# A change to a kernel

A Trainium2 kernel in Tile. Each change is traced through the code before it is run; then its result is given, and at the end why.

## The inputs

From the reference program:

~~~python
D_MODEL = 1024
BATCH = 1
SEQ = 256
DEPTH = 2
D_FF = 2816
DSA_HEADS = 4
DSA_HEAD_DIM = 128
IDX_HEADS = 8
IDX_DIM = 64
TOPK_MAX = 256
RWKV_HEADS = 8
RWKV_HEAD_DIM = 64
RWKV_WIDTH = RWKV_HEADS * RWKV_HEAD_DIM
DECAY_LORA = 64
AAA_LORA = 64
GATE_LORA = 128
RWKV_GN_EPS = 64e-5
DIFF_HEADS = 4
DIFF_QK_DIM = 64
DIFF_V_DIM = 2 * DIFF_QK_DIM
N_BRANCH = 3
BRANCH_WIDTH = 512
Q_BLOCK = 128
NORM_EPS = 1e-6
A_QKV = DSA_HEADS * DSA_HEAD_DIM
A_IQ = IDX_HEADS * IDX_DIM
DSA_SEGMENTS = (A_QKV, A_QKV, A_QKV, A_IQ, IDX_DIM, IDX_HEADS)
RWKV_SEGMENTS = (RWKV_WIDTH, RWKV_WIDTH, RWKV_WIDTH, DECAY_LORA, AAA_LORA, GATE_LORA)
DIFF_SEGMENTS = (DIFF_HEADS * 2 * DIFF_QK_DIM, DIFF_HEADS * 2 * DIFF_QK_DIM, DIFF_HEADS * DIFF_V_DIM)
GATE_COLS = N_BRANCH * D_MODEL
GROUP_SEGMENTS = (sum(DSA_SEGMENTS), sum(RWKV_SEGMENTS), sum(DIFF_SEGMENTS), GATE_COLS)
D_IN = sum(GROUP_SEGMENTS)
RWKV_STREAM = sum(RWKV_SEGMENTS)
kernel_name = 'hybrid_dsa_rwkv7_diffattn_block'
~~~

The reference program's inputs, by name, type and shape:

~~~text
x: float32 [1, 256, 1024]
ffn1_norm_pre: float32 [2, 1024]
ffn1_norm_post: float32 [2, 1024]
ffn1_w_gate: float32 [2, 1024, 2816]
ffn1_w_up: float32 [2, 1024, 2816]
ffn1_w_down: float32 [2, 2816, 1024]
mix_norm_pre: float32 [2, 1024]
mix_norm_post: float32 [2, 1024]
w_in: float32 [2, 1024, 8520]
rwkv_mu: float32 [2, 1792]
rwkv_w0: float32 [2, 512]
rwkv_w_up: float32 [2, 64, 512]
rwkv_a0: float32 [2, 512]
rwkv_a_up: float32 [2, 64, 512]
rwkv_g_up: float32 [2, 128, 512]
rwkv_k_k: float32 [2, 512]
rwkv_k_a: float32 [2, 512]
rwkv_r_k: float32 [2, 512]
rwkv_ln_w: float32 [2, 512]
rwkv_ln_b: float32 [2, 512]
diff_lambda_q1: float32 [2, 64]
diff_lambda_k1: float32 [2, 64]
diff_lambda_q2: float32 [2, 64]
diff_lambda_k2: float32 [2, 64]
diff_subln: float32 [2, 128]
w_branch: float32 [2, 3, 512, 1024]
w_out: float32 [2, 1024, 1024]
ffn2_norm_pre: float32 [2, 1024]
ffn2_norm_post: float32 [2, 1024]
ffn2_w_gate: float32 [2, 1024, 2816]
ffn2_w_up: float32 [2, 1024, 2816]
ffn2_w_down: float32 [2, 2816, 1024]
~~~

## The kernel

This version passes the check below. Parts that the changes do not touch are left out, as marked.

~~~python
import math
from contextlib import ExitStack, contextmanager
import numpy as np
import concourse.bass as bass
from concourse import mybir
F32 = mybir.dt.float32
F32R = mybir.dt.float32r
I32 = mybir.dt.int32
AF = mybir.ActivationFunctionType
OP = mybir.AluOpType
AX = mybir.AxisListType
D = 1024
T = 256
DEPTH = 2
FF = 2816
EPS = 1e-6
RING = 4
EXTRA = 7
WARM = 13, 6
LAG = 2
SHARE = 3
GN_EPS = 64e-5
CDEC = math.exp(-0.5)
C_Q, C_K, C_V, C_QI, C_KI = 0, 512, 1024, 1536, 2048
C_RW = 2120
C_DQ, C_DK, C_DV = 3912, 4424, 4936
C_G = 5448
NEG = -1.0e30
LOW = -3.0e38
USED = -3.4e38
class Block:
    def __init__(self, tc, ins, out, ctx):
        self.tc, self.nc, self.ins, self.out = tc, tc.nc, ins, out
        self.cst = self.pool(ctx, "cst")
        self.xp = self.pool(ctx, "xp")
        self.x = [None, None]
        self.hp = self.pool(ctx, "hp")
# ... lines 38 to 41 left out
        self.junk = self.pool(ctx, "junk", 2)
        self.sq = self.pool(ctx, "sq", 1)
        self.st = self.pool(ctx, "st", 4)
        self.dr = self.pool(ctx, "dr", 2, space=bass.MemoryType.DRAM)
        self.acc = self.pool(ctx, "acc", 3, space=bass.MemoryType.PSUM)
# ... lines 47 to 50 left out
        self.last = self.tr = self.dma = self.after_load = None
        self.first = ()
        self.consts = self.constants()
        next(self.consts)
    def pool(self, ctx, name, bufs=1, **kw):
        if "space" not in kw:
            kw["reuse_waits"] = "tile"
        return ctx.enter_context(self.tc.tile_pool(name=name, bufs=bufs, **kw))
    def pn(self):
        return self.tc.high_priority(offset=6000000)
    def p0(self):
        return self.tc.high_priority(offset=4000000)
    def pe(self):
        return self.tc.high_priority(offset=3000000)
    def p1(self):
        return self.tc.high_priority(offset=2000000)
    @contextmanager
    def behind(self, *ins):
        with ExitStack() as c:
            for i in ins:
                if i is not None:
                    c.enter_context(self.tc.issue_after(i.ins))
            yield
    def bank(self, pool, name="ps"):
        return pool.tile([128, 512], F32, name=name, tag="b")
    def wide(self):
        self.turn += 1
        return self.bank((self.acc, self.rwp)[self.turn % 2])
    def constants(self):
        nc, c = self.nc, self.cst
        def t(shape, name, dt=F32):
            return c.tile(shape, dt, name=name)
        jz = self.gbp.tile([128, D], F32, name="jf", tag="gb")
# ... lines 84 to 88 left out
        def cmp(name, op):
            m = t([128, 128], name)
            nc.vector.tensor_scalar(m, jf, 0.0, None, op0=op)
            return m
        with self.pn():
            self.ident = cmp("ident", OP.is_equal)
        self.one = t([128, 1], "one")
# ... lines 96 to 103 left out
        def blk(d, m):
            nc.gpsimd.memset(m, 1.0)
            v = m.rearrange("p (b c) -> p b c", c=d)
            nb = 128 // d
            nc.gpsimd.affine_select(out=v, in_=v, compare_op=OP.is_ge, fill=0.0, base=0,
                                    pattern=[[-d, nb], [0, d]], channel_multiplier=1)
            nc.gpsimd.affine_select(out=v, in_=v, compare_op=OP.is_ge, fill=0.0, base=d - 1,
                                    pattern=[[d, nb], [0, d]], channel_multiplier=-1)
            return m
# ... lines 113 to 122 left out
        ind4 = self.gbp.tile([128, D], F32, name="ind", tag="gb")[:4, :256].rearrange("p (j x) -> p j x", j=2)
# ... lines 124 to 132 left out
        def causal(name, keep, fill):
            m = t([128, 256], name)
            nc.gpsimd.memset(m, keep)
            nc.gpsimd.affine_select(out=m[:, 128:256], in_=m[:, 128:256], compare_op=OP.is_ge, fill=fill, base=0,
                                    pattern=[[-1, 128]], channel_multiplier=1)
            return m
        self.cmS = causal("cmS", 0.0, LOW)
    def keep_warm(self, n):
        with self.pn(), self.behind(self.tr):
            ps = self.bank(self.acc)
            for _ in range(n):
                self.nc.tensor.matmul(ps, self.zero[:, :128], self.zero, start=True, stop=True)
    def tick(self):
        for job in list(self.jobs):
            with self.p1(), self.behind(self.last):
                if next(job, job) is job:
                    self.jobs.remove(job)
    def drain(self, *jobs):
        while any(j in self.jobs for j in jobs):
            self.tick()
    def start(self, job):
        self.jobs.append(job)
        return job
    def load(self, src, k, n):
        raw = self.rawp.tile([128, 2048], F32, name="raw", tag="raw")
        r = raw[:, :k * n].rearrange("p (k n) -> p k n", n=n)
        with self.p0():
            cut = k if self.dma is not None else k // 2
            for a, b in ((0, cut), (cut, k)):
                if a < b:
                    self.dma = self.nc.sync.dma_start(r[:, a:b], src[a * 128:b * 128].rearrange("(k p) n -> p k n", p=128))
        if self.after_load is not None:
            f, self.after_load = self.after_load, None
            with self.behind(self.dma):
                f()
        return r
    def split(self, src, k, n, pool=None):
        pool = pool or self.ring
        hi = pool.tile([128, 1024], F32R, name="wh", tag="wh")[:, :k * n].rearrange("p (k n) -> p k n", n=n)
        lo = pool.tile([128, 1024], F32R, name="wl", tag="wl")[:, :k * n].rearrange("p (k n) -> p k n", n=n)
        with self.p0(), self.behind(*(self.first if self.last is None else ())):
            self.splits += 1
            pair = self.split_to(hi, lo, src, self.nc.gpsimd if self.share and self.splits % self.share == 0 else None)
        if self.last is None:
            self.first = pair
        return hi, lo
    def split_to(self, hi, lo, src, engine=None):
        return self.nc.scalar.copy(hi, src), (engine or self.nc.vector).tensor_sub(lo, src, hi.bitcast(F32))
    def mm3(self, ps, xh, xl, wh, wl, first, last, weights_stationary):
        mm = self.nc.tensor.matmul
        if weights_stationary:
            mm(ps, wh, xl, start=first, stop=False)
            mm(ps, wh, xh, start=False, stop=False)
            self.last = mm(ps, wl, xh, start=False, stop=last)
        else:
            mm(ps, xl, wh, start=first, stop=False)
            mm(ps, xh, wh, start=False, stop=False)
            self.last = mm(ps, xh, wl, start=False, stop=last)
    def run_skew(self, steps, head=0, tail=0):
        n = len(steps)
# ... lines 193 to 195 left out
        held = {}
        for j, (t, i) in enumerate(order):
            if self.later and (head and j == head - 1 or tail and j == len(order) - 1):
                self.later.pop(0)()
            if t == 0:
                wait = RING <= i < head or i >= n - tail
                held[i] = steps[i][0](self.extra if wait else self.ring)
            steps[i][1](t, held[i])
            self.tick()
    def steps_b(self, rows, n, ksteps, xk, psum, done=None):
        per = max(1, min(1024 // n, ksteps))
        steps, ps, raws = [], {}, {}
        nb = (n + 511) // 512
        def mk(k0):
            def ld(pool):
                if k0 % (2 * per) == 0:
                    kk = min(2 * per, ksteps - k0)
                    raws[0] = self.load(rows(k0, kk), kk, n)
                o = k0 % (2 * per)
                return self.split(raws[0][:, o:o + per, :], per, n, pool)
            def go(t, w):
                if k0 == 0:
                    ps[t] = [psum() for _ in range(nb)]
                for kk in range(per):
                    xh, xl = xk(k0 + kk, t)
                    for b in range(nb):
                        c0, c1 = b * 512, min(n, b * 512 + 512)
                        self.mm3(ps[t][b][:, :c1 - c0], xh, xl, w[0][:, kk, c0:c1], w[1][:, kk, c0:c1],
                                 k0 + kk == 0, k0 + kk == ksteps - 1, False)
                if k0 + per == ksteps and done is not None:
                    done(t, ps[t])
            return ld, go
        for k0 in range(0, ksteps, per):
            steps.append(mk(k0))
        return steps
    def load_a(self, w, c0, n):
        return self.load(w[:, c0:c0 + n], 8, n)
    def gemm_a(self, raw, n, ps):
        for j in range((n + 127) // 128):
            m = min(128, n - j * 128)
            wh, wl = self.split(raw[:, :, j * 128:j * 128 + m], 8, m)
            for k in range(8):
                self.mm3(ps[:m, j * 256:(j + 1) * 256], self.hh[:, k, :], self.hl[:, k, :],
                         wh[:, k, :], wl[:, k, :], k == 0, k == 7, True)
                if k % 8 == 7:
                    self.tick()
    def bcast(self, row, n, pool, tag, name):
        g = pool.tile([128, n], F32, name=name, tag=tag)
        with self.p0(), self.behind(self.dma):
            self.nc.sync.dma_start(g, bass.AP(tensor=row.tensor, offset=row.offset, ap=[[0, 128], [1, n]]))
        return g
    def rstd(self, parts, width):
        nc = self.nc
        ss = self.st.tile([128, 2], F32, name="ss")
        s = 1.0 / math.sqrt(width)
        for i, p in enumerate(parts):
            j = self.sq.tile([128, 512], mybir.dt.bfloat16, name="junk")
            nc.scalar.activation(j, p, AF.Square, scale=s, accum_out=ss[:, i:i + 1])
        r = self.st.tile([128, 1], F32, name="rstd")
        nc.vector.tensor_scalar(r, ss[:, 0:1], ss[:, 1:2], EPS, op0=OP.add, op1=OP.add)
        nc.gpsimd.tensor_tensor(r, r, self.mhalf[:, 0:1], op=OP.pow)
        return r
    def pre_norm(self, t):
# ... lines 259 to 261 left out
        if t == 0:
            ph, l = self.phases[0]
            self.gpre = self.bcast(self.ins[f"{ph}_norm_pre"][l], D, self.gbp, "gb", "gpre")
            self.new_h()
        else:
            self.phases.pop(0)
        g, xns = self.gpre, []
        with self.pn():
            xs = [self.x[t][:, h * 512:(h + 1) * 512] for h in range(2)]
            r = self.rstd(xs, D)
            for h in range(2):
                xn = self.junk.tile([128, 512], F32, name="xn")
                nc.vector.scalar_tensor_tensor(xn, xs[h], r, g[:, h * 512:(h + 1) * 512], op0=OP.mult, op1=OP.mult)
                xns.append(xn)
        def rest():
            with self.pn(), self.behind(self.last):
                for h in range(2):
                    ps = self.bank(self.atp).rearrange("p (k c) -> p k c", c=128)
                    for k in range(4):
                        self.tr = nc.tensor.transpose(ps[:, k, :], xns[h][:, k * 128:(k + 1) * 128], self.ident)
                    sl = (slice(None), slice(h * 4, h * 4 + 4), slice(t * 128, t * 128 + 128))
                    pair = self.split_to(self.hh[sl], self.hl[sl], ps)
                if self.last is None:
                    self.first = pair
        if self.last is None:
            rest()
        else:
            self.later.append(rest)
    def new_h(self):
        self.hh = self.hp.tile([128, 8, T], F32R, name="hh")
        self.hl = self.hp.tile([128, 8, T], F32R, name="hl")
    def hx(self, k, t):
        s = slice(t * 128, t * 128 + 128)
        return self.hh[:, k, s], self.hl[:, k, s]
    def post_norm(self, t, ps, g, factor):
        nc = self.nc
        with self.pn():
            r = self.rstd(ps, D)
            for h in range(2):
                s = slice(h * 512, h * 512 + 512)
                y = self.junk.tile([128, 512], F32, name="xn")
                nc.vector.scalar_tensor_tensor(y, ps[h], r, g[:, s], op0=OP.mult, op1=OP.mult)
                nc.vector.scalar_tensor_tensor(self.x[t][:, s], y, factor, self.x[t][:, s], op0=OP.mult, op1=OP.add)
                if not self.phases:
                    nc.sync.dma_start(self.out[0, t * 128:t * 128 + 128, s], self.x[t][:, s])
        self.pre_norm(t)
    def ffn(self, l, p, ctx):
        nc, ins = self.nc, self.ins
        wg, wu, wd = (ins[f"{p}_w_{n}"][l] for n in ("gate", "up", "down"))
        self.extra = self.pool(ctx, "extra", EXTRA)
        gp = self.pool(ctx, "gp")
        gh = [gp.tile([128, 2, T], F32R, name=f"gh{i}") for i in range(11)]
        gl = [gp.tile([128, 2, T], F32R, name=f"gl{i}") for i in range(11)]
        gate = {}
        def gate_done(t, ps):
            gate[t] = ps[0]
        def up_done(t, ps):
            with self.p1():
                a = self.junk.tile([128, 512], F32, name="xn")
                nc.scalar.activation(a, gate[t], AF.Silu)
                nc.vector.tensor_mul(a, a, ps[0])
                tr = self.bank(self.atp).rearrange("p (k c) -> p k c", c=128)
                for k in range(4):
                    nc.tensor.transpose(tr[:, k, :], a[:, k * 128:(k + 1) * 128], self.ident)
                for q in range(2):
                    s = slice(t * 128, t * 128 + 128)
                    self.split_to(gh[q][:, :, s], gl[q][:, :, s], tr[:, 2 * q:2 * q + 2, :])
        def rows(w):
            return lambda k0, k: w[k0 * 128:(k0 + k) * 128, 0:512]
        acc = self.wide
        self.run_skew(self.steps_b(rows(wg), 512, 8, self.hx, acc, gate_done)
                      + self.steps_b(rows(wu), 512, 8, self.hx, acc, up_done), head=8 if self.last is not None else 4)
        for b in range(2, 11):
            rg = self.load_a(wg, b * 256, 256)
            ru = self.load_a(wu, b * 256, 256)
            pg, pu = acc(), acc()
            self.gemm_a(rg, 256, pg)
            self.gemm_a(ru, 256, pu)
            with self.p1():
                a = self.junk.tile([128, 512], F32, name="xn")
                nc.scalar.activation(a, pg, AF.Silu)
                nc.vector.tensor_mul(a, a, pu)
                self.split_to(gh[b], gl[b], a.rearrange("p (k c) -> p k c", c=T))
        gpost = self.bcast(ins[f"{p}_norm_post"][l], D, self.gbp, "gb", "gpost")
        def gx(k, t):
            s = slice(t * 128, t * 128 + 128)
            return gh[k // 2][:, k % 2, s], gl[k // 2][:, k % 2, s]
        self.run_skew(self.steps_b(lambda k0, k: wd[k0 * 128:(k0 + k) * 128, :], D, 22, gx, acc,
                                   lambda t, ps: self.post_norm(t, ps, gpost, 0.5)), tail=EXTRA)
    def params(self, l):
        nc, ins, prm = self.nc, self.ins, self.prm
        rows = self.ep.tile([128, 512], F32, name="prow", tag="s")[:34, :128]
        r = 0
        with self.p0(), self.behind(self.dma):
            for name, n in (("mu", 14), ("w0", 4), ("a0", 4), ("k_k", 4), ("k_a", 4), ("r_k", 4)):
                nc.sync.dma_start(rows[r:r + n, :], ins[f"rwkv_{name}"][l].rearrange("(r c) -> r c", c=128))
                r += n
            self.wau = prm.tile([128, 512], F32, name="wau")
            nc.sync.dma_start(self.wau[0:64, :], ins["rwkv_w_up"][l])
            nc.sync.dma_start(self.wau[64:128, :], ins["rwkv_a_up"][l])
            self.gup = prm.tile([128, 512], F32, name="gup")
            nc.sync.dma_start(self.gup, ins["rwkv_g_up"][l])
        self.sub = self.bcast(ins["diff_subln"][l], 128, prm, "sub", "sub")
        self.li = 0.8 - 0.6 * math.exp(-0.3 * l)
        with self.p1():
            nc.vector.tensor_scalar_mul(self.sub, self.sub, 1.0 - self.li)
        lq = self.ep.tile([128, 512], F32, name="lq", tag="s")[:, :256].rearrange("p (a c) -> p a c", c=64)
        with self.p0(), self.behind(self.dma):
            for i, n in enumerate(("q1", "k1", "q2", "k2")):
                row = ins[f"diff_lambda_{n}"][l]
                nc.sync.dma_start(lq[:, i, :], bass.AP(tensor=row.tensor, offset=row.offset, ap=[[0, 128], [1, 64]]))
        with self.p1():
            ps = self.bank(self.atp)
            nc.tensor.transpose(ps[:, :34], rows, self.ident[:34, :34])
            col = prm.tile([128, 34], F32, name="col")
# ... lines 377 to 379 left out
            self.omu = prm.tile([128, 14], F32, name="omu")
            nc.vector.tensor_scalar(self.omu, self.mu, -1.0, 1.0, op0=OP.mult, op1=OP.add)
            self.oka = prm.tile([128, 4], F32, name="oka")
            nc.vector.tensor_scalar(self.oka, self.k_a, -1.0, 1.0, op0=OP.mult, op1=OP.add)
            self.rkb = prm.tile([128, 4, 2], F32, name="rkb")
            nc.vector.tensor_tensor(self.rkb, self.bones[:, None, :].to_broadcast([128, 4, 2]),
                                    self.r_k[:, :, None].to_broadcast([128, 4, 2]), op=OP.mult)
            pr = self.ep.tile([128, 512], F32, name="lpr", tag="s")[:, :128].rearrange("p (a c) -> p a c", c=64)
            lv = lq.rearrange("p (a b) c -> p a b c", b=2)
            nc.vector.tensor_tensor(pr, lv[:, :, 0, :], lv[:, :, 1, :], op=OP.mult)
            e = prm.tile([128, 2], F32, name="lam2")
            nc.vector.tensor_reduce(e, pr, axis=AX.X, op=OP.add)
            self.lam2 = e
    def mixer(self, l, ctx):
# ... lines 394 to 397 left out
        for t in range(2):
            d = self.dr.tile([128, D], F32, name=f"xd{t}")
            nc.sync.dma_start(d, self.x[t])
            xd.append(d)
        acc = lambda: self.bank(self.acc)
        va, vd = (self.xp.tile([128, 2, 512], F32, name=n, tag=tag) for n, tag in (("va", "x0"), ("vd", "x1")))
        def rows(c0):
            return lambda k0, k: w[k0 * 128:(k0 + k) * 128, c0:c0 + 512]
        def keep(dst):
            def f(t, ps):
                with self.pe():
                    nc.scalar.copy(dst[:, t, :], ps[0])
            return f
        wb = ins["w_branch"][l]
        gates, mx, kept = {}, {}, {}
        def gate(n, t, h):
            if n != 1 and (n, h) != (0, 0):
                return self.ep.tile([128, 512], F32, name="g", tag="s")
            key, o = (n, t if n == 1 else 0), h if n == 1 else t
            if not o:
                kept[key] = (self.tp.tile([128, 1024], F32, name="g1", tag="qk", bufs=4) if n == 1 else
                             self.xp.tile([128, 1024], F32, name="g0", tag="x0"))
            return kept[key][:, o * 512:o * 512 + 512]
        def gate_steps(n, h, acc=acc):
            def gate_done(t, ps):
                with self.pe():
                    gates[n, t, h] = gate(n, t, h)
                    nc.scalar.copy(gates[n, t, h], ps[0])
            return self.steps_b(rows(C_G + n * D + h * 512), 512, 8, self.hx, acc, gate_done)
        self.ep = self.pool(ctx, "ep", 10, side="right")
        with ExitStack() as c0:
            self.extra = self.pool(c0, "extra", 3)
            self.run_skew(self.steps_b(rows(C_V), 512, 8, self.hx, self.wide, keep(va))
                          + gate_steps(2, 0, self.wide), head=8)
        self.yp = self.pool(ctx, "yp")
        self.y2 = self.pool(ctx, "y2")
        c2 = ExitStack()
        c2.__enter__()
        self.tp = self.pool(c2, "tp", 2)
        c1 = ExitStack()
        c1.__enter__()
        self.rs = self.pool(c1, "rs", 2, side="right")
        self.lp = self.pool(c1, "lp", 12, side="right")
        self.arp = self.pool(c1, "arp", 4, side="right")
        self.params(l)
        def cols(c0, tag):
            d = self.tp.tile([128, 4, T], F32, name=tag, tag="qk", bufs=4)
            for b in range(2):
                raw = self.load_a(w, c0 + b * 256, 256)
                ps = acc()
                self.gemm_a(raw, 256, ps)
                with self.pe():
                    nc.scalar.copy(d[:, 2 * b:2 * b + 2, :], ps.rearrange("p (j c) -> p j c", c=T))
            return d
        self.gp = None
        st = {}
        self.share = SHARE
        st["qi"] = cols(C_QI, "qi")
        raw = self.load_a(w, C_KI, 72)
        ps = acc()
        self.gemm_a(raw, 72, ps)
        with self.pe():
            st["kw"] = self.tp.tile([128, 512], F32, name="kw", tag="rl", bufs=1)[:72, :T]
            nc.scalar.copy(st["kw"], ps[:72, :T])
        dsa = self.start(self.dsa(st, va))
        rwkv = self.rwkv_in(w, l, st)
        st["q"] = cols(C_Q, "q")
        st["k"] = cols(C_K, "k")
        self.run_skew(self.steps_b(rows(C_DV), 512, 8, self.hx, acc, keep(vd)))
        st["dq"] = cols(C_DQ, "dq")
        while "scored" not in st:
            self.tick()
        st["dk"] = cols(C_DK, "dk")
        diff = self.start(self.diff(st, vd))
        for n, h in ((1, 0), (1, 1), (0, 0), (0, 1), (2, 1)):
            self.run_skew(gate_steps(n, h))
        self.share = 0
        self.drain(rwkv)
        c1.__exit__(None, None, None)
        self.gp = self.pool(ctx, "gp", side="right")
        def pieces(y):
            return lambda k, t: tuple(p[k // 2][:, k % 2, t * 128:t * 128 + 128] for p in y)
        yb = self.new_y(self.gp)
        with self.p1():
            for i in range(2):
                self.split_to(yb[0][i], yb[1][i], st["yb"][:, 2 * i:2 * i + 2, :])
        def proj_steps(n, y, prev=None, last=False, acc=acc):
            def proj_done(h):
                def f(t, ps):
                    with self.p1():
                        g = gates[n, t, h]
                        nc.vector.tensor_mul(g, g, ps[0])
                        if prev is not None:
                            nc.vector.tensor_add(g, g, gates[prev, t, h])
                        if last:
                            tr = self.bank(self.atp).rearrange("p (k c) -> p k c", c=128)
                            for k in range(4):
                                nc.tensor.transpose(tr[:, k, :], g[:, k * 128:(k + 1) * 128], self.ident)
                            mx[t, h] = [self.ep.tile([128, 4, 128], F32R, name=n, tag="s") for n in ("mh", "ml")]
                            self.split_to(*mx[t, h], tr)
                return f
            out = []
            for h in range(2):
                src = lambda k0, k, h=h: wb[n, k0 * 128:(k0 + k) * 128, h * 512:h * 512 + 512]
                out += self.steps_b(src, 512, 4, pieces(y), acc, proj_done(h))
            return out
        self.drain(dsa, diff)
        with self.p1(), self.behind(self.exp):
            for g in gates.values():
                nc.scalar.activation(g, g, AF.Sigmoid)
        self.run_skew(proj_steps(1, yb))
        self.run_skew(proj_steps(0, st["ya"], prev=1))
        for t in range(2):
            self.x[t] = self.xp.tile([128, D], F32, name=f"xr{t}", tag=f"x{t}")
            nc.sync.dma_start(self.x[t], xd[t])
        gpost = self.bcast(ins["mix_norm_post"][l], D, self.gbp, "gb", "gpost")
        c2.__exit__(None, None, None)
        self.extra = self.pool(ctx, "extra", EXTRA)
        steps = proj_steps(2, st["yc"], prev=0, last=True, acc=self.wide)
        wo = ins["w_out"][l]
        steps += self.steps_b(lambda k0, k: wo[k0 * 128:(k0 + k) * 128, :], D, 8,
                              lambda k, t: tuple(p[:, k % 4, :] for p in mx[t, k // 4]), self.wide,
                              lambda t, ps: self.post_norm(t, ps, gpost, 1.0))
        self.run_skew(steps, tail=EXTRA)
    def new_y(self, pool):
        return [[pool.tile([128, 2, T], F32R, name=n, tag="y", bufs=8 if pool is self.gp else 4) for _ in range(2)]
                for n in ("yh", "yl")]
    def softmax(self, lm, n, S, name):
        nc = self.nc
        nm = self.st.tile([128, 4], F32, name="nm" + name)
        sm = self.st.tile([128, 4], F32, name="sm" + name)
        nc.vector.tensor_reduce(nm[:, :n], lm, axis=AX.X, op=OP.max, negate=True)
        for i in range(n):
            self.exp = nc.scalar.activation(lm[:, i, :], lm[:, i, :], AF.Exp, bias=nm[:, i:i + 1], accum_out=sm[:, i:i + 1])
        nc.vector.reciprocal(sm[:, :n], sm[:, :n])
        return sm
    def dsa(self, st, va):
        nc = self.nc
        qi, kw = st["qi"], st["kw"]
        ki = self.tp.tile([128, T], F32, name="ki", bufs=1)
        ps = self.bank(self.atp)
        nc.tensor.matmul(ps[:, :T], self.id2, kw[0:64, :], start=True, stop=True)
        nc.scalar.copy(ki, ps[:, :T])
        wi = self.tp.tile([128, 2, 8], F32, name="wi", bufs=1)
        ps = self.bank(self.atp)
        for t in range(2):
            nc.tensor.transpose(ps[:, t * 8:t * 8 + 8], kw[64:72, t * 128:t * 128 + 128], self.ident[64:72, 64:72])
        nc.scalar.mul(wi, ps[:, :16].rearrange("p (t h) -> p t h", h=8), 8 ** -0.5)
        sel = []
        for t in range(2):
            S = 128 * (t + 1)
            o = 256 - S
            ts = slice(t * 128, t * 128 + 128)
            sc = self.tp.tile([128, S], F32, name="sc", tag="sc", bufs=2)
            for b in range(4):
                yield
                ps = self.bank(self.atp)[:, :2 * S].rearrange("p (j s) -> p j s", s=S)
                rw = slice(b % 2 * 64, b % 2 * 64 + 64)
                heads = [2 * (b // 2 * 2 + j) + b % 2 for j in range(2)]
                for j in range(2):
                    nc.tensor.matmul(ps[:, j, :], qi[rw, heads[j] // 2, ts], ki[rw, :S], start=True, stop=True)
                rl = self.tp.tile([128, 512], F32, name="rl", tag="rl", bufs=1)[:, :2 * S].rearrange("p (j s) -> p j s", s=S)
                nc.scalar.activation(rl, ps, AF.Relu, scale=0.125)
                for j in range(2):
                    src = self.cmS[:, o:] if b == 0 and j == 0 else sc
                    nc.vector.scalar_tensor_tensor(sc, rl[:, j, :], wi[:, t, heads[j]:heads[j] + 1], src,
                                                   op0=OP.mult, op1=OP.add)
            for _ in range(8):
                m8 = self.st.tile([128, 8], F32, name="m8")
# ... lines 567 to 570 left out
            sel.append(sc)
        st["scored"] = True
        while "k" not in st:
            yield
        q, k = st["q"], st["k"]
        pt0 = self.tp.tile([128, 4, T], F32, name="pt0", tag="pt0", bufs=1)
        pt1 = self.tp.tile([128, 4, 128], F32, name="pt1", tag="pt1", bufs=1)
        for t in range(2):
            S = 128 * (t + 1)
            ts = slice(t * 128, t * 128 + 128)
            lm = self.tp.tile([128, 1024], F32, name="lm", tag="lm", bufs=1)[:, :4 * S].rearrange("p (j s) -> p j s", s=S)
            for h2 in range(2):
                yield
                ps = self.bank(self.atp)[:, :2 * S].rearrange("p (j s) -> p j s", s=S)
                for j in range(2):
                    nc.tensor.matmul(ps[:, j, :], q[:, 2 * h2 + j, ts], k[:, 2 * h2 + j, :S], start=True, stop=True)
                nc.vector.scalar_tensor_tensor(lm[:, 2 * h2:2 * h2 + 2, :], ps, 128 ** -0.5,
                                               sel[t][:, None, :].to_broadcast([128, 2, S]), op0=OP.mult, op1=OP.add)
            rs = self.softmax(lm, 4, S, "a")
            for h in range(4):
# ... lines 591 to 593 left out
            for s in range(t + 1):
                yield
                ps = self.bank(self.atp).rearrange("p (h c) -> p h c", c=128)
                for h in range(4):
                    nc.tensor.transpose(ps[:, h, :], lm[:, h, s * 128:s * 128 + 128], self.ident)
                nc.scalar.copy(pt0[:, :, ts] if s == 0 else pt1, ps)
        y = st["ya"] = self.new_y(self.y2)
        for h2 in range(2):
            yield
            ps = self.bank(self.atp).rearrange("p (j c) -> p j c", c=T)
            for j in range(2):
                h = 2 * h2 + j
                hs = slice(h * 128, h * 128 + 128)
                nc.tensor.matmul(ps[:, j, :], va[:, 0, hs], pt0[:, h, :], start=True, stop=False)
                nc.tensor.matmul(ps[:, j, 128:], va[:, 1, hs], pt1[:, h, :], start=False, stop=True)
            self.split_to(y[0][h2], y[1][h2], ps)
        st["attended"] = True
    def diff(self, st, vd):
        nc = self.nc
# ... lines 613 to 619 left out
        lam = self.prm.tile([128, 1], F32, name="lam")
        nc.vector.tensor_scalar(lam, e[:, 0:1], e[:, 1:2], self.li, op0=OP.subtract, op1=OP.add)
        for t in range(2):
            S = 128 * (t + 1)
            o = 256 - S
            ts = slice(t * 128, t * 128 + 128)
            pt0 = self.tp.tile([128, 4, 128], F32, name="dpt0", tag="pt0", bufs=1)
            pt1 = self.tp.tile([128, 4, 128], F32, name="dpt1", tag="pt1", bufs=1) if t else None
            for h2 in range(2):
                lm = self.tp.tile([128, 1024], F32, name="lm", tag="lm", bufs=1)[:, :4 * S].rearrange(
                    "p (j s) -> p j s", s=S)
                for mp in range(2):
                    yield
                    ps = self.bank(self.atp)[:, :2 * S].rearrange("p (j s) -> p j s", s=S)
                    rw = slice(mp * 64, mp * 64 + 64)
                    for j in range(2):
                        h = 2 * h2 + j
                        nc.tensor.matmul(ps[:, j, :], q[rw, h, ts], k[rw, h, :S], start=True, stop=True)
                    nc.vector.scalar_tensor_tensor(lm[:, 2 * mp:2 * mp + 2, :], ps, 0.125,
                                                   self.cmS[:, None, o:].to_broadcast([128, 2, S]),
                                                   op0=OP.mult, op1=OP.add)
                rs = self.softmax(lm, 4, S, "d")
                for j in range(2):
                    p0, p1 = lm[:, j, :], lm[:, 2 + j, :]
                    nc.vector.tensor_scalar(p1, p1, rs[:, 2 + j:3 + j], lam, op0=OP.mult, op1=OP.mult)
                    nc.vector.scalar_tensor_tensor(p0, p0, rs[:, j:j + 1], p1, op0=OP.mult, op1=OP.subtract)
                for _ in range(LAG):
                    yield
                for s in range(t + 1):
                    yield
                    ps = self.bank(self.atp)[:, :256].rearrange("p (h c) -> p h c", c=128)
                    for j in range(2):
                        nc.tensor.transpose(ps[:, j, :], lm[:, j, s * 128:s * 128 + 128], self.ident)
                    nc.scalar.copy((pt1 if s else pt0)[:, 2 * h2:2 * h2 + 2, :], ps)
            yield
            ps = self.bank(self.atp).rearrange("p (h c) -> p h c", c=128)
            for h in range(4):
                hs = slice(h * 128, h * 128 + 128)
                nc.tensor.matmul(ps[:, h, :], pt0[:, h, :], vd[:, 0, hs], start=True, stop=t == 0)
                if t:
                    nc.tensor.matmul(ps[:, h, :], pt1[:, h, :], vd[:, 1, hs], start=False, stop=True)
            ss = self.st.tile([128, 4], F32, name="dss")
            for h in range(4):
                j = self.sq.tile([128, 512], mybir.dt.bfloat16, name="junk")
# ... lines 664 to 666 left out
            yt = self.junk.tile([128, 512], F32, name="yt", tag="xn").rearrange("p (h c) -> p h c", c=128)
# ... lines 668 to 673 left out
        while self.gp is None:
            yield
        y = st["yc"] = self.new_y(self.gp)
        for t, yt in enumerate(yts):
            yield
            ps = self.bank(self.atp).rearrange("p (h c) -> p h c", c=128)
            for h in range(4):
                nc.tensor.transpose(ps[:, h, :], yt[:, h, :], self.ident)
            for i in range(2):
                sl = (slice(None), slice(None), slice(t * 128, t * 128 + 128))
                self.split_to(y[0][i][sl], y[1][i][sl], ps[:, 2 * i:2 * i + 2, :])
    def rwkv_in(self, w, l, st):
        nc = self.nc
        def shifted(dst, m0):
            raw = self.load_a(w, C_RW + m0 * 128, 256)
            ps = self.bank(self.acc)
            self.gemm_a(raw, 256, ps)
            with self.pe():
                for j in range(2):
                    z, p = dst[j], ps[:, j * T:(j + 1) * T]
                    nc.scalar.mul(z, p, self.omu[:, m0 + j:m0 + j + 1])
                    nc.vector.scalar_tensor_tensor(z[:, 1:T], p[:, 0:T - 1], self.mu[:, m0 + j:m0 + j + 1], z[:, 1:T],
                                                   op0=OP.mult, op1=OP.add)
        wa = self.rs.tile([128, T], F32, name="wa", bufs=1)
        sg = self.rs.tile([128, T], F32, name="sg", bufs=1)
        shifted([wa, sg], 12)
        strip = self.rs.tile([128, 16, 16], F32, name="strip", tag="q", bufs=8)
        halves = [dict(hf=hf, sg=sg) for hf in range(2)]
        self.start(self.rwkv_lora(halves, wa, sg))
        for hf, h in enumerate(halves):
            for n, m0 in (("k", 4), ("v", 8), ("r", 0)):
                d = self.ep.tile([128, 2, T], F32, name=n, tag="s")
                shifted([d[:, 0, :], d[:, 1, :]], m0 + 2 * hf)
                h[n] = d
            if hf == 0:
                self.start(self.rwkv_pre(h, strip))
        def job():
            yield from self.rwkv_pre(halves[1], strip)
            while "ready" not in halves[0]:
                yield
            Z = yield from self.rwkv_solve(list(zip(halves[0]["up"], halves[1]["up"])), strip)
            yield from self.rwkv(halves, Z, l, st)
        return self.start(job())
    def rwkv_lora(self, halves, wa, sg):
# ... lines 718 to 720 left out
        for hf, h in enumerate(halves):
            yield
            if hf:
                pair = self.yp.tile([128, 4, T], F32, name="lora", tag="yb")
                h["sw"], h["a"] = pair[:, 0:2, :], pair[:, 2:4, :]
            else:
                for n in ("sw", "a"):
                    h[n] = self.ep.tile([128, 2, T], F32, name=n, tag="s")
            pss = [self.bank(self.rwp).rearrange("p (j c) -> p j c", c=T) for _ in range(2)]
            for j in range(2):
                pr = 2 * hf + j
                for ps, rows in zip(pss, (slice(0, 64), slice(64, 128))):
                    nc.tensor.matmul(ps[:, j, :], self.wau[rows, pr * 128:pr * 128 + 128], wa[rows, :],
                                     start=True, stop=True)
            for dst, ps, bias in ((h["sw"], pss[0], self.w0), (h["a"], pss[1], self.a0)):
                for j in range(2):
                    nc.scalar.activation(dst[:, j, :], ps[:, j, :], AF.Sigmoid, bias=bias[:, 2 * hf + j:2 * hf + j + 1])
    def rwkv_pre(self, h, strip):
        nc = self.nc
        hf, r, k, v, sw, a = (h[n] for n in ("hf", "r", "k", "v", "sw", "a"))
        E = lambda name: self.ep.tile([128, 2, T], F32, name=name, tag="s")
        vt = h["vt"] = self.rs.tile([128, 2, 256], F32, name="vt", bufs=2)
        ps = self.bank(self.rwp).rearrange("p (c j x) -> p c j x", c=2, j=2)
        for c in range(2):
            for j in range(2):
                nc.tensor.transpose(ps[:, c, j, :], v[:, j, c * 128:c * 128 + 128], self.ident)
        nc.scalar.copy(vt, ps.rearrange("p c j x -> p c (j x)"))
        kk = E("kk")
        for j in range(2):
# ... lines 750 to 752 left out
        yield
        nb = self.bank(self.rwp)
        for c in range(2):
            for j in range(2):
                nc.tensor.matmul(nb[:, c * 4 + j * 2:c * 4 + j * 2 + 2], sq[:, j, c * 128:c * 128 + 128], self.bones,
                                 start=True, stop=True)
        rn = self.st.tile([128, 8], F32, name="rn")
        nc.vector.tensor_scalar_max(rn, nb[:, :8], 1e-24)
        nc.gpsimd.tensor_tensor(rn, rn, self.mhalf, op=OP.pow)
        kp = E("kp")
        for j in range(2):
            i = 2 * hf + j
            nc.vector.tensor_scalar(kp[:, j, :], a[:, j, :], self.k_a[:, i:i + 1], self.oka[:, i:i + 1],
                                    op0=OP.mult, op1=OP.add)
        nc.vector.tensor_mul(kp, kp, k)
        rk = E("rk")
        nc.vector.tensor_mul(rk, r, kp)
        for _ in range(2 * LAG):
            yield
        nb = self.bank(self.rwp)
        for c in range(2):
            for j in range(2):
                nc.tensor.matmul(nb[:, c * 4 + j * 2:c * 4 + j * 2 + 2], rk[:, j, c * 128:c * 128 + 128],
                                 self.rkb[:, 2 * hf + j, :], start=True, stop=True)
        bn = h["bn"] = self.rs.tile([128, 8], F32, name="bn", bufs=2)
        nc.vector.tensor_copy(bn, nb[:, :8])
        ps = self.bank(self.rwp)
        for c in range(2):
            nc.tensor.transpose(ps[:4, c * 128:c * 128 + 128], rn[:, c * 4:c * 4 + 4], self.ident)
        rnT = [self.rs.tile([128, 256], F32R, name="rnT", tag="q", bufs=8)[:4] for _ in range(2)]
        self.split_to(*rnT, ps[:4, :T])
        cs = E("cs")
        for j in range(2):
            for c in range(2):
                s = slice(c * 128, c * 128 + 128)
                nc.vector.tensor_tensor_scan(cs[:, j, s], self.one.to_broadcast([128, 128]), sw[:, j, s], 0.0,
                                             op0=OP.mult, op1=OP.add)
        cm = self.rs.tile([128, 4], F32, name="cm", bufs=2)
        c4 = cs.rearrange("p j (c x) -> p (j c) x", x=128)
# ... lines 792 to 794 left out
        sp = h["sp"] = self.rs.tile([128, 2], F32, name="sp", bufs=2)
        cmv = cm.rearrange("p (j c) -> p j c", c=2)
        dsum = self.rs.tile([128, 2], F32, name="dsum", bufs=2)
        nc.vector.tensor_add(dsum, cs[:, :, 127], cmv[:, :, 1])
        yield
        ps = self.bank(self.rwp).rearrange("p (j c) -> p j c", c=T)
        for j in range(2):
            for i in range(2):
# ... lines 803 to 810 left out
        bk = self.gbp.tile([128, 2, 2, T], F32, name=f"bk{hf}", tag="gb")
        beta, kappa = h["beta"], h["kappa"] = bk[:, 0], bk[:, 1]
        nc.vector.tensor_mul(beta, a, e2)
        ar = h["ar"] = [self.arp.tile([128, 2, 2, 128], F32, name=f"ar{c}", tag="s") for c in range(2)]
# ... lines 815 to 819 left out
        h["up"] = [self.lp.tile([128, 4, 128], F32, name=f"up{i}", tag="s") for i in range(3)]
        yield
        pss = [self.bank(self.rwp).rearrange("p (u x) -> p u x", x=128) for _ in range(2)]
        for u in range(4):
            c, j = u // 2, u % 2
# ... lines 825 to 827 left out
        for b, ps in enumerate(pss):
            if b:
                yield
            L = self.lp.tile([128, 4, 128], F32, name="L", tag="s")
            nc.vector.tensor_tensor(L, ps, self.mstrict[:, None, :].to_broadcast([128, 4, 128]), op=OP.mult)
            tmp = self.lp.tile([128, 4, 128], F32, name="tmp", tag="s")
# ... lines 834 to 846 left out
    def rwkv_solve(self, Ls, strip):
        nc = self.nc
        S = lambda name: self.rs.tile([128, 16, 16], F32, name=name, tag="q", bufs=8)
        d1 = self.dr.tile([16, 128, 16], F32, name="d1")
        nc.sync.dma_start(d1.rearrange("u t c -> t u c"), strip)
        lb, X, XT, pr = S("lb"), S("X"), S("XT"), S("pr")
# ... lines 853 to 863 left out
        d2 = self.dr.tile([16, 128, 16], F32, name="d2")
        nc.sync.dma_start(d2.rearrange("u (b i) c -> (u b) i c", i=16), XT)
        zs = S("zs")
        nc.sync.dma_start(zs, d2.rearrange("u t c -> t u c"))
        d3 = self.dr.tile([1024, 16], F32, name="d3")
        nc.sync.dma_start(d3.rearrange("(b i) c -> b i c", i=16), X[0:128:2])
        xs = self.rs.tile([128, 8, 16], F32, name="xs", tag="q", bufs=8)
# ... lines 871 to 874 left out
        for q in range(4):
            Zs.append(self.ep.tile([128, 4, 128], F32, name="Z", tag="s"))
            nc.vector.tensor_tensor(Zs[q].rearrange("p u (g x) -> p u g x", x=16),
                                    zs[:, 4 * q:4 * q + 4, None, :].to_broadcast([128, 4, 8, 16]), d16, op=OP.mult)
            if q < 2:
                Ts.append(self.ep.tile([128, 4, 128], F32, name="T", tag="s"))
# ... lines 881 to 883 left out
        for i, mask in enumerate(self.lev):
# ... lines 885 to 889 left out
            for g in range(2):
                yield
                if i:
                    zc = self.ep.tile([128, 4, 128], F32, name="zc", tag="s")
# ... lines 894 to 904 left out
                W = self.lp.tile([128, 4, 128], F32, name="W", tag="s")
# ... lines 906 to 916 left out
    def rwkv(self, halves, Z, l, st):
        nc = self.nc
        L4 = lambda name: self.lp.tile([128, 512], F32, name=name, tag="s")
        Q = lambda name: self.rs.tile([128, 256], F32, name=name, tag="q", bufs=8)
# ... lines 921 to 945 left out
        for c in range(2):
# ... lines 947 to 994 left out
            for hf, h in enumerate(halves):
# ... lines 996 to 1008 left out
                mean = self.st.tile([128, 4], F32, name="mean")
# ... lines 1010 to 1015 left out
                var = self.st.tile([128, 4], F32, name="var")
# ... lines 1017 to 1031 left out
        y = st["yb"] = self.yp.tile([128, 4, T], F32, name="yb", tag="yb")
# ... lines 1033 to 1039 left out
def hybrid_block(tc, ins, out, phases=None):
    nc = tc.nc
    with ExitStack() as ctx:
        b = Block(tc, ins, out, ctx)
        x = ins["x"][0]
        phases = phases or [(p, l) for l in range(DEPTH) for p in ("ffn1", "mix", "ffn2")]
        b.phases = list(phases)
        def load_x(t):
            b.x[t] = b.xp.tile([128, D], F32, name=f"x{t}", tag=f"x{t}")
            with b.p0():
                nc.sync.dma_start(b.x[t], x[t * 128:t * 128 + 128, :])
        def second():
            with b.behind(*b.first):
                b.pre_norm(1)
            b.later.pop()()
        load_x(0)
        b.keep_warm(WARM[0])
        b.pre_norm(0)
        b.keep_warm(WARM[1])
        b.after_load = lambda: load_x(1)
        b.later.append(second)
        for ph, l in phases:
            with ExitStack() as c:
                if ph == "mix":
                    b.mixer(l, c)
                else:
                    b.ffn(l, ph, c)
_INS = ["x", "ffn1_norm_pre", "ffn1_norm_post", "ffn1_w_gate", "ffn1_w_up", "ffn1_w_down", "mix_norm_pre",
# ... lines 1068 to 1071 left out
_OUTS = [((1, T, D), "float32")]
def kernel(**inputs):
# ... lines 1074 to 1080 left out
    for name in _INS:
        a = _np.ascontiguousarray(inputs[name])
        arrays[f"in_{name}_dram"] = a
        args[name] = nc.dram_tensor(f"in_{name}_dram", a.shape, _mybir.dt.from_np(a.dtype), kind="ExternalInput").ap()
    outs = []
    for i, (shape, dtype) in enumerate(_OUTS):
        dt = _mybir.dt.from_np(_np.dtype(dtype))
        outs.append(nc.dram_tensor(f"out_{i}_dram", shape, dt, kind="ExternalOutput").ap())
# ... lines 1089 to 1093 left out
~~~

## The check

Each version is built for the chip and then run in the instruction-level simulator with its race detector on. The run must end, and the outputs must be finite and agree with the reference within bounds. A version can fail by a data race, a semaphore race, a deadlock, NaN or inf, wrong values, a read of memory that it has not written, or a refusal by the build. The simulator fills memory that was never written with NaN and refuses most reads of bytes that still belong to an earlier tile. Tile gives a tile its slot at its first write; tiles of one tag take their slots in the order in which the code first writes them, while other ready work may be reordered; a deadlock over slots is found when the kernel is built. The race detector takes semaphore waits and drains, with what follows from them, as order. Queue order serves between TensorE's matmuls and transposes, except in the row-tile case below; on another engine it does not order a compute instruction's write after an earlier compute instruction's read, whatever the distance. It also counts as data races, when nothing orders them, two engines on one PSUM bank and 32-partition quadrant, reads included; two matmuls from different row tiles of one tiling mode into one bank and quadrant; and two Pool instructions in which different Q7 cores both read or both write the same 16 partitions, the cores being counted from each operand's start partition. A wait on an engine's compute instruction covers its earlier compute instructions. Most reads of SBUF or PSUM bytes last written under another tensor's name are refused, padding included.

## Change 1, to the kernel above

~~~diff
--- before.py
+++ after.py
@@ -230,15 +230,21 @@
         return steps
     def load_a(self, w, c0, n):
         return self.load(w[:, c0:c0 + n], 8, n)
-    def gemm_a(self, raw, n, ps):
+    def gemm_a(self, raw, n, psum, out, scope):
+        mm = self.nc.tensor.matmul
         for j in range((n + 127) // 128):
             m = min(128, n - j * 128)
             wh, wl = self.split(raw[:, :, j * 128:j * 128 + m], 8, m)
+            ps = psum()[:m]
             for k in range(8):
-                self.mm3(ps[:m, j * 256:(j + 1) * 256], self.hh[:, k, :], self.hl[:, k, :],
-                         wh[:, k, :], wl[:, k, :], k == 0, k == 7, True)
-                if k % 8 == 7:
-                    self.tick()
+                two = [lambda **kw: mm(ps, wh[:, k, :], self.h[:, k].rearrange("p a c -> p (a c)"), **kw),
+                       lambda **kw: mm(ps[:, :T], wl[:, k, :], self.hh[:, k, :], **kw)]
+                for i, f in enumerate(two if k < 7 else two[::-1]):
+                    self.last = f(start=k == i == 0, stop=k == 7 and i == 1)
+            self.tick()
+            with scope():
+                d = out(j, m)
+                self.nc.vector.tensor_tensor(d, ps[:, :T], ps[:, T:], op=OP.add)
     def bcast(self, row, n, pool, tag, name):
         g = pool.tile([128, n], F32, name=name, tag=tag)
         with self.p0(), self.behind(self.dma):
@@ -288,8 +294,8 @@
         else:
             self.later.append(rest)
     def new_h(self):
-        self.hh = self.hp.tile([128, 8, T], F32R, name="hh")
-        self.hl = self.hp.tile([128, 8, T], F32R, name="hl")
+        self.h = self.hp.tile([128, 8, 2, T], F32R, name="h")
+        self.hl, self.hh = self.h[:, :, 0, :], self.h[:, :, 1, :]
     def hx(self, k, t):
         s = slice(t * 128, t * 128 + 128)
         return self.hh[:, k, s], self.hl[:, k, s]
@@ -334,13 +340,13 @@
         for b in range(2, 11):
             rg = self.load_a(wg, b * 256, 256)
             ru = self.load_a(wu, b * 256, 256)
-            pg, pu = acc(), acc()
-            self.gemm_a(rg, 256, pg)
-            self.gemm_a(ru, 256, pu)
+            a, u = (self.junk.tile([128, 512], F32, name=n, tag=n) for n in ("xn", "un"))
+            self.gemm_a(rg, 256, acc, lambda j, m: a[:, j * T:(j + 1) * T], self.p1)
             with self.p1():
-                a = self.junk.tile([128, 512], F32, name="xn")
-                nc.scalar.activation(a, pg, AF.Silu)
-                nc.vector.tensor_mul(a, a, pu)
+                nc.scalar.activation(a, a, AF.Silu)
+            self.gemm_a(ru, 256, acc, lambda j, m: u[:, j * T:(j + 1) * T], self.p1)
+            with self.p1():
+                nc.vector.tensor_mul(a, a, u)
                 self.split_to(gh[b], gl[b], a.rearrange("p (k c) -> p k c", c=T))
         gpost = self.bcast(ins[f"{p}_norm_post"][l], D, self.gbp, "gb", "gpost")
         def gx(k, t):
@@ -444,21 +450,15 @@
             d = self.tp.tile([128, 4, T], F32, name=tag, tag="qk", bufs=4)
             for b in range(2):
                 raw = self.load_a(w, c0 + b * 256, 256)
-                ps = acc()
-                self.gemm_a(raw, 256, ps)
-                with self.pe():
-                    nc.scalar.copy(d[:, 2 * b:2 * b + 2, :], ps.rearrange("p (j c) -> p j c", c=T))
+                self.gemm_a(raw, 256, acc, lambda j, m: d[:, 2 * b + j, :], self.pe)
             return d
         self.gp = None
         st = {}
         self.share = SHARE
         st["qi"] = cols(C_QI, "qi")
         raw = self.load_a(w, C_KI, 72)
-        ps = acc()
-        self.gemm_a(raw, 72, ps)
-        with self.pe():
-            st["kw"] = self.tp.tile([128, 512], F32, name="kw", tag="rl", bufs=1)[:72, :T]
-            nc.scalar.copy(st["kw"], ps[:72, :T])
+        st["kw"] = self.tp.tile([128, 512], F32, name="kw", tag="rl", bufs=1)[:72, :T]
+        self.gemm_a(raw, 72, acc, lambda j, m: st["kw"], self.pe)
         dsa = self.start(self.dsa(st, va))
         rwkv = self.rwkv_in(w, l, st)
         st["q"] = cols(C_Q, "q")
@@ -686,11 +686,11 @@
         nc = self.nc
         def shifted(dst, m0):
             raw = self.load_a(w, C_RW + m0 * 128, 256)
-            ps = self.bank(self.acc)
-            self.gemm_a(raw, 256, ps)
+            zs = self.junk.tile([128, 512], F32, name="xn")
+            self.gemm_a(raw, 256, lambda: self.bank(self.acc), lambda j, m: zs[:, j * T:(j + 1) * T], self.pe)
             with self.pe():
                 for j in range(2):
-                    z, p = dst[j], ps[:, j * T:(j + 1) * T]
+                    z, p = dst[j], zs[:, j * T:(j + 1) * T]
                     nc.scalar.mul(z, p, self.omu[:, m0 + j:m0 + j + 1])
                     nc.vector.scalar_tensor_tensor(z[:, 1:T], p[:, 0:T - 1], self.mu[:, m0 + j:m0 + j + 1], z[:, 1:T],
                                                    op0=OP.mult, op1=OP.add)
~~~

### Trace

1. The hunks, in order.
 - `gemm_a` takes `psum`, `out` and `scope`. Each 128-column piece j takes its own bank `ps = psum()[:m]`. Three matmuls per k become two: `wh` against 512 columns of `self.h[:, k]`, and `wl` against `self.hh` into `ps[:, :T]`. A VectorE `tensor_tensor` add of the two bank halves writes `out(j, m)`.
 - `new_h` makes one F32R tile `h` of [128, 8, 2, T]; `hl` and `hh` become views of it.
 - `ffn` takes `a` (tag "xn") and `u` (new tag "un") from `junk`, then Silu on `a` in SBUF, then `a * u`.
 - `cols` writes `d[:, 2 * b + j, :]` through `out`; `kw` is obtained before its `gemm_a` and written by the add.
 - `shifted` stages into `zs` (tag "xn") and reads `zs` where it read PSUM.

2. Are the matmul shapes legal? `self.h[:, k]` is [128, 2, 256], contiguous, merged to [128, 512]. The output is [m, 512] fp32, 2 KiB, one bank. The moving limit is 512, so this fits. The narrow one is [m, 256] from `hh`, which has unit step within a given k. For `C_KI`, m = 72 and `ps[:72]` starts at partition 0. Shapes close.

3. Do the flags accumulate correctly? `start=k == i == 0` is true only at k = 0, i = 0, the wide matmul, which clears and writes all 512 columns. At k = 0, i = 1, `wl` adds into columns 0..255. At k = 3 both add. At k = 7 the list is reversed: the narrow matmul goes first, and the wide one has i = 1 and `stop=True`. So columns 0..255 hold wh·hl + wl·hh and columns 256..511 hold wh·hh. Their sum is the old three-term product, with no term lost. TensorE order holds between these writes, and both use full rows of the array.

4. Do the lambdas bind the wrong k, `wh` or `ps`? Each pair is called inside the same k iteration, before k moves. `out` lambdas take j as a parameter, and `b` in `cols` is read while `gemm_a` runs. These close on `self.last = f(...)` being executed in the loop.

5. Who writes `h`? `pre_norm`'s `self.split_to(self.hh[sl], self.hl[sl], ps)` writes k = 0..3 and 4..7 for each t into the two views. Size is 8·2·256·4 = 16384 bytes, equal to two former tiles of 8192, under one pool `hp`. `lo` reads `hi.bitcast(F32)` only as the argument it receives, as before. `hx` still slices [128, 128]. The wide matmul at the first b of `ffn` reads both t halves, which have been written because the preceding `run_skew` used them for t = 0 and t = 1.

6. Junk slots: tag "xn" has two. In `ffn`, `a` is written in two halves by the adds and fully read by Silu, the multiply and `split_to`; `u` has its own two slots. Growth is 2·2048 = 4096 bytes; the whole SBUF total cannot be formed from the printed lines. In `shifted`, `zs` is written at j = 0 and 1, then read by `nc.scalar.mul` and the shifted add. `diff` keeps `yt` tiles of tag "xn" until `self.gp` exists, which could hold both slots. But `self.start(self.diff(st, vd))` follows all of `rwkv_in`, so no `zs` waits behind a held `yt`. No slot cycle appears.

7. `kw`: `st["kw"]` is a 72-row view of tag "rl", bufs 1; the add writes all 72 × 256 before `self.start(self.dsa(st, va))`. `dsa` later first-writes `rl` after its uses of `kw`, so the slot order is unchanged.

8. Banks: for n = 256, two banks are taken per call instead of one. `acc` has three and each is freed by its add. The add is traced after the matmuls of its own bank and before the next `psum()`, and the next `psum()` of the same slot waits on the release. In `shifted`, PSUM readers drop from ScalarE plus VectorE to VectorE only. No unordered pair of engines on one bank arises, since Tile orders the add after the last matmul.

9. Is the new operand set of the add legal? The line is `self.nc.vector.tensor_tensor(d, ps[:, :T], ps[:, T:], op=OP.add)`. Both inputs are slices of `ps`, which comes from `acc` or `self.wide`, pools in `MemoryType.PSUM`. Both are full tensors [m, 256], not pointer scalars. The Trainium skill's PSUM page states that a VectorE instruction may take at most one tensor input from PSUM; with two, the second is read as zeros and no error is reported. Every call of `gemm_a` runs this line, so the violation is met on every schedule, first in `ffn` at b = 2.

10. Does another printed line use such a form? `nc.vector.tensor_mul(a, a, ps[0])` has one PSUM input; the removed `tensor_mul(a, a, pu)` also had one, since `a` had been brought to SBUF by Silu. `scalar_tensor_tensor(lm..., ps, ..., sel...)` has one as well. Nothing in the passing code therefore shows that the two-PSUM form is accepted.

11. What would follow if the instruction ran as the skill describes? `ps[:, T:]` holds the main product wh·hh, and read as zeros it leaves only the correction terms. Every `gemm_a` result would then be almost zero: finite, and far from the reference. If an operand check exists in the build, the refusal precedes any run.

12. Weighing: the accumulation, views, closures, slots and bank ordering all close. The one fault is certain on every schedule: two PSUM tensor inputs to one VectorE add. The build is the first place where an illegal operand would be met, so a refusal is the forecast. Wrong values are the close second, if the instruction is let through.

Verdict before the run: the build refuses it (chance of passing: 14 in 100).

### Result

The version was refused by the build.

~~~text
AssertionError: tensor_tensor: in0 and in1 cannot both be in PSUM; an instruction reads at most one non-scalar input from PSUM (copy one to SBUF first)
  line 1090, in kernel: hybrid_block(tc, args, outs[0])
  line 1066, in hybrid_block: b.ffn(l, ph, c)
  line 344, in ffn: self.gemm_a(rg, 256, acc, lambda j, m: a[:, j * T:(j + 1) * T], self.p1)
  line 247, in gemm_a: self.nc.vector.tensor_tensor(d, ps[:, :T], ps[:, T:], op=OP.add)
~~~

## Trying a fix

Step 9 found this. The message's in0 and in1 are `ps[:, :T]` and `ps[:, T:]` at line 247, first reached through line 344. For this `tensor_tensor` add, one half must reach SBUF first; `d` can hold it, so no new tile is needed. No other printed line takes two PSUM tensors.

~~~diff
--- before.py
+++ after.py
@@ -245,5 +245,6 @@
             with scope():
                 d = out(j, m)
-                self.nc.vector.tensor_tensor(d, ps[:, :T], ps[:, T:], op=OP.add)
+                self.nc.scalar.copy(d, ps[:, T:])
+                self.nc.vector.tensor_tensor(d, d, ps[:, :T], op=OP.add)
     def bcast(self, row, n, pool, tag, name):
         g = pool.tile([128, n], F32, name=name, tag=tag)
~~~

The add now reads one PSUM tensor and one SBUF tensor. ScalarE and VectorE both read the bank, but the add needs the copied `d`, so their reads are ordered, and the slot is released after both. The sum is unchanged. The chief risk is space: tag "un" still adds 4096 bytes per partition, and the total rests on left-out pool lines. Left-out uses of `junk` could also matter for `zs`. A pass is likelier than not. Chance of passing: 66 in 100.

The patched version was refused by the build.

~~~text
ValueError: Not enough space for pool "arp" with 8 kb per partition, max_allocated=0 in MemoryType.SB. There was 4.71875 kb per partition left
  Pool allocated at kernel.py:58
  line 1091, in kernel: hybrid_block(tc, args, outs[0])
  line 1043, in hybrid_block: with ExitStack() as ctx:
~~~

### A second try, on top of the first

The first fault is gone; a space fault that it hid now shows. Pool "arp" asks for 8 kb per partition, four buffers of 2 kb, and 4.71875 kb is left, so 3.28125 kb is missing. The first patch allocates nothing, and `h` is as large as the two tiles it replaced. The change's only added storage is tag "un" of `junk`: two [128, 512] F32 slots, 4 kb. `junk` opens before the mixer and stays open, so the ffn-only tag weighs on "arp" too. A repair must give back at least 3.28125 kb. Putting `u` in tag "xn" gives back all 4 kb. The two slots suffice: each pair `a`, `u` is read to its end before the next pair is written, and printed earlier xn tiles are finished by then.

~~~diff
--- before.py
+++ after.py
@@ -342,5 +342,5 @@
             rg = self.load_a(wg, b * 256, 256)
             ru = self.load_a(wu, b * 256, 256)
-            a, u = (self.junk.tile([128, 512], F32, name=n, tag=n) for n in ("xn", "un"))
+            a, u = (self.junk.tile([128, 512], F32, name=n, tag="xn") for n in ("xn", "un"))
             self.gemm_a(rg, 256, acc, lambda j, m: a[:, j * T:(j + 1) * T], self.p1)
             with self.p1():
~~~

With 4 kb returned, 8.71875 kb is left for "arp", which needs 8, and the printed storage is as large as in the passing kernel. In `ffn`, `a` is first written before `u`, and all their readers come before the next pair, so no slot cycle is seen. The pre-norm `rest` jobs that hold two xn tiles run before this loop. What remains open is `zs` beside left-out uses of `junk`, and any later fault; a pass is likely. Chance of passing: 82 in 100.

The patched version passed the check.

The check passes, so both refusals are cured for the check, and the patched version was not run on a chip. The copy into `d` was not passed alone, because the space refusal followed it. What is given up: `u` loses its own slots, so the next block's `a` waits until a tile of the previous pair has been read to its end, and each piece takes one more ScalarE instruction. The two matmuls per k and the merged `h` stay.

## Why change 1 failed

Two rules decide the case. A VectorE instruction may take at most one non-scalar input from PSUM; the skill's PSUM page gives the limit and the builder asserts it while the line is traced. Before the change the three products accumulated into one column range, so nothing had to be added out of two bank halves.

The second rule is that all SBUF pools open at one time must fit in a partition together, and a new tag without `offset=` costs its buffer count times its largest tile for as long as its pool is open. Before the change the ffn loop took one `junk` tile per block and read the other operand straight from PSUM, so no second tag was needed.

On a chip. The build refuses this version, so no program exists and nothing reaches a chip.

On a chip. The build refuses this version, so no program exists and nothing reaches a chip.

The trace in hindsight. Step 9 decided the first refusal: it names the line, both PSUM operands, the rule and the first place met, `ffn` at b = 2. Step 12 chose the build over wrong values without a printed line for the check; the message settles that doubt.

Step 12 is false where it speaks of "the one fault": the space fault lay behind the first refusal. Its word that the slots close passes over the SBUF total that step 6 had left open. Step 6 had the growth of 4096 bytes right and left the SBUF total open; the limit was met in the mixer, where pool "arp" is opened.

Steps 2 to 8 were not run for the refused version; the pass tests them only with the patched version as a whole, in which `u` no longer has the slots of its own that step 6 gives it and ScalarE reads the bank beside the VectorE of step 8.

To carry over. When a change has a VectorE instruction combine tensors from PSUM, count its non-scalar PSUM inputs, whether they lie in one bank or in two: two are refused, so bring one of them to SBUF first. Count a new tag's bytes against every phase in which its pool stays open, not only the phase that uses it.
